# A change to a kernel

A Trainium2 kernel in raw Bass. Each change is traced through the code before it is run; then its result is given, and at the end why.

## The inputs

From the reference program:

~~~python
D_MODEL = 1024
BATCH = 1
SEQ = 1024
DEPTH = 1
HEAD_DIM = 64
SWA_HEADS = 8
SWA_KV_HEADS = 2
SWA_WINDOW = 128
DSA_HEADS = 8
DSA_KV_RANK = 128
IDX_HEADS = 8
IDX_DIM = 64
IDX_TOPK_MAX = 256
DSA_QBLOCK = 128
REL_BUCKETS = 32
REL_MAX_DIST = 128
N_SELF_HEADS = SWA_HEADS + DSA_HEADS
MEM_LEN = 256
MEM_HEADS = 4
MEM_HEAD_DIM = D_MODEL // MEM_HEADS
D_FF = 4 * D_MODEL
DN_ALPHA = (2.0 * DEPTH) ** 0.25
DN_BETA = (8.0 * DEPTH) ** -0.25
LN_EPS = 1e-5
NEG_INF = -1e30
IN_SPLITS = (SWA_HEADS * HEAD_DIM,
             SWA_KV_HEADS * HEAD_DIM,
             SWA_KV_HEADS * HEAD_DIM,
             DSA_HEADS * HEAD_DIM,
             DSA_KV_RANK,
             IDX_HEADS * IDX_DIM,
             IDX_DIM,
             IDX_HEADS)
D_IN = sum(IN_SPLITS)
MIX_WIDTH = (SWA_HEADS + DSA_HEADS) * HEAD_DIM
GRID_W = 64
CTX_LEN = 256
N_MIXERS = 2
M_HEADS = 4
M_DV = D_MODEL // M_HEADS
M_DK = M_DV // 2
M_CHUNK = 128
F_GROUPS = 8
F_GROUP_DIM = D_MODEL // F_GROUPS
def setup_inputs(seed=0):
    out = dict(first_inputs(seed))
    for name, value in second_inputs(seed + 1).items():
        if name != "x":
            out[name + "_2"] = value
    return out
def setup_inputs(seed=0):
    import zlib
    import numpy as np
    out = dict(_drawn_inputs(seed))
    spreads = {}
    factors = {'b_in': 4.199,
     'swa_sinks': 22.079,
     'dsa_kv_norm_g': 6.282,
     'idx_k_ln_g': 5.163,
     'idx_k_ln_b': 8.0,
     'b_o': 2.748,
     'xa_bq': 52.223,
     'xa_bkv': 4.273,
     'xa_bo': 2.711,
     'b_up': 3.939,
     'b_down': 2.961,
     'ffn_conv_b_2': 7.803}
    for name, (base, spread) in spreads.items():
        noise = np.random.default_rng([zlib.crc32(name.encode()), seed]).standard_normal(out[name].shape)
        drawn = base * np.exp(spread * noise) if base else spread * noise
        out[name] = __import__('jax').numpy.asarray(drawn.astype(out[name].dtype))
    for name, factor in factors.items():
        out[name] = (out[name] * factor).astype(out[name].dtype)
    return out
~~~

## The kernel

This version passes the check below. Parts that the changes do not touch are left out, as marked.

~~~python
from contextlib import ExitStack
import numpy as np
import concourse.bass as bass
from concourse import mybir
F32 = mybir.dt.float32
F32R = mybir.dt.float32r
BF16 = mybir.dt.bfloat16
I32 = mybir.dt.int32
ALU = mybir.AluOpType
ACT = mybir.ActivationFunctionType
AX = mybir.AxisListType
P = 128
D = 1024
T = 1024
NT = T // P
KC = D // P
MEM = 256
# ... lines 18 to 31 left out
BW = 512
# ... lines 33 to 36 left out
MISC = 2 * P + DH + NH
# ... lines 38 to 45 left out
def bases(*stages):
    at, out = 0, {}
    for name, n in stages:
        out[name] = at
        at += n
# ... lines 51 to 61 stand in the diff
BITS = 32
FIRST_ROUNDS = (1,) * 8 + (2,) * 9 + (1,) * 6
PLACES = ("first", "out", "query0", "banded", "ix0", "ix1", "turned", "ada", "query1")
# ... lines 65 to 117 left out
def build_program(nc, I, out):
    with ExitStack() as ctx:
# ... lines 120 to 130 left out
        x_d = nc.dram_tensor("x_scratch", (P, NT * D), F32, kind="Internal").ap()
        XR, XR_r = sb_twice("x_rows", [P, NT, D])
# ... lines 133 to 135 left out
        Q, Q_r = sb_twice("wide", [P, 8, T])
        ROW = sb("rows", [P, 3, D])
# ... lines 138 to 144 left out
        st = sb("stats", [P, 32, 6])
        mv = sb("mean_var", [P, 32, 2])
# ... lines 147 to 149 left out
        PS = ctx.enter_context(nc.psum_tensor("psum", [P, 8, BW], F32))
# ... lines 151 to 167 left out
        stf = st[:, :, :].rearrange("p a b -> p (a b)")
# ... lines 169 to 173 left out
        misc = view(R, 9216, (NT, MISC))
# ... lines 175 to 216 left out
        memT = view(R, 2048, (KC, MEM))
        xkT = view(R, 4096, (KC, MEM))
        xv = view(R, 6144, (2, D))
# ... lines 220 to 225 left out
        WLO = [view(w, 0, (4 * BW,)) for w in WBr_f]
        WHI = [view(w, 4 * BW, (4 * BW,)) for w in WBr_f]
        X_HI = XT_r
# ... lines 229 to 232 left out
        X_LO3 = view(R_r, 0, (KC, T))
        X_LO0 = [view(R_r, at + k * T, (T,)) for at, ks in ((0, 4), (8192, 4)) for k in range(ks)]
        Q_HI, Q_LO = X_HI, X_LO1
        HALF = BW // 2
# ... lines 237 to 240 left out
        NC = NT
# ... lines 242 to 302 left out
        def s(name):
            if name not in S:
                S[name] = sem(name)
            return S[name]
        f_ready, f_free, t_ready, t_free = s("f_ready"), s("f_free"), s("t_ready"), s("t_free")
# ... lines 308 to 313 left out
        fine = []
        blocks = []
        def block_of(pieces, done_sem, done_at):
            blocks.append((pieces, done_sem, done_at))
        part = {}
        def split_block_of(pieces, k, n, done_sem, done_at):
            part[len(blocks)] = (k, n)
            fine.append(len(blocks))
            block_of(pieces, done_sem, done_at)
# ... lines 323 to 352 left out
        def mi_tile(t):
            return FT["mif"] + t if t < 4 else TT["misc"] + t - 4
        WO0 = len(blocks)
        def fine_blocks(w, sem_, at, tiles):
# ... lines 357 to 363 stand in the diff
                         (FT if ds_ is f_ready else TT)[name] + tiles * (j + 1))
# ... lines 365 to 371 stand in the diff
            for j in range(2):
                block_of([None, None], f_ready, FT["up"] + 8 * g + 4 * j + 4)
            for j in range(2):
                block_of([None], t_ready, TT["down"] + 16 * g + (8 * j + 8 if g < N_UP - 1 else 16))
        assert UP0 % 2 == 0
        M0 = len(blocks)
        m_w = I["m_in_w_2"][0]
        for name, a0, n, ds_, tiles in (("ck", 512, 1, t_ready, 2), ("cv", 1024, 2, t_ready, 2)):
# ... lines 380 to 386 left out
        for i, (a0, done, at) in enumerate(((1024, t_ready, TT["mv"] + 4), (1024 + BW, t_ready, TT["mv"] + 8), (512, f_ready, FT["mkf"] + 4))):
            for q in range(2):
                part[len(blocks)] = (4, BW)
                fine.append(len(blocks))
                block_of([m_w[BW * q:BW * q + BW, a0:a0 + BW].rearrange("(k p) n -> p k n", p=P)],
                         done if q else s("m_half"), at if q else i + 1)
        def m_tile(i, t):
            if t < 4:
# ... lines 395 to 401 stand in the diff
        N_G = (N_CH - 6) // 4
        for n in (0, 3, 3, 1, 1) + (3, 3, 3, 3, 1, 1) * N_G + (3, 3, 3, 1, 1):
            block_of([None] * n, f_ready, 0)
# ... lines 405 to 411 left out
        def split_count(b):
            return fine.index(b) + 1 + (4 * N_UP if b >= UP0 else 0)
        def loaded(b):
            return 16 * sum(len(p) for i, (p, _, _) in enumerate(blocks[:b + 1]) if i % 2 == b % 2)
        CTX_STEPS = [(c if d == 0 else 1 - c, d) for c in range(2) for d in range(2)]
        X_STEPS = [(c if d == 0 else NC - 1 - c, d) for c in range(NC) for d in range(2)]
        block = ctx.enter_context(nc.Block())
# ... lines 419 to 425 stand in the diff
            def load(b):
                if b >= 2:
                    sp.wait_ge(blocks[b - 2][1], blocks[b - 2][2])
                if b in fine:
                    for piece in blocks[b][0]:
                        a, z, src = piece if b < WO0 else (0, cut(WRAW[b % 2], b).shape[2], piece)
# ... lines 432 to 440 left out
            for b in range(WO0):
                load(b)
                if b == 3:
                    sp.dma_start(QB_RAW.rearrange("p (k n) -> p k n", k=KC), cols_of(w_in_w, 768, 768 + HALF)).then_inc(s("qb_in"), 16)
                if b == 1:
                    sp.wait_ge(f_free, FT["vb"] + 2)
# ... lines 447 to 455 left out
            sp.wait_ge(f_ready, FT["qb0b"] + 2)
# ... lines 457 to 474 left out
            sp.dma_start(vrow, I["xa_bkv"][0, D:2 * D].partition_broadcast(P)).then_inc(s("mem_in"), 16)
# ... lines 476 to 480 left out
            for gi in range(2):
                for d in range(2):
                    a = 3072 + 8 * d + 4 * gi
                    sp.dma_start(GW[:, :, 64 * gi + 32 * d:64 * gi + 32 * d + 4], cols_of(m_w, a, a + 4)).then_inc(s("gw_in"), 16)
# ... lines 485 to 490 stand in the diff
                    sp.dma_start(WRAW[j].rearrange("p (k n) -> p k n", k=KC), I["w_up"][0][:, bass.ds(g * BW + 256 * j, 256)]
                                 .rearrange("(k p) n -> p k n", p=P)).then_inc(w_in[j], 16)
# ... lines 493 to 497 left out
                                 .rearrange("(k p) n -> p k n", p=P)).then_inc(w_in[j], 16)
# ... lines 499 to 505 stand in the diff
            for j in range(4):
# ... lines 507 to 516 left out
            for h in range(2):
                sp.dma_start(XRf[:, 4 * D * h:4 * D * h + 4 * D], x_d[:, 4 * D * h:4 * D * h + 4 * D]).then_inc(s("x_back"), 16)
# ... lines 519 to 521 left out
            for t in range(NT // 2):
                sp.wait_ge(s("x_new"), t + 1)
                sp.dma_start(x_d[:, D * t:D * t + D], XR[:, t, :]).then_inc(s("x_out2"), 16)
# ... lines 525 to 528 left out
            sp.wait_ge(t_ready, down0)
# ... lines 530 to 536 left out
            with sp.Fori(0, N_G) as g:
                sp.wait_ge(t_ready, g * 16 + (down0 + 8))
                load_up(g, 3, WRAW[0], w_in[0])
                sp.wait_ge(t_ready, g * 16 + (down0 + 16))
# ... lines 541 to 549 left out
            sp.wait_ge(t_ready, down0 + 16 * N_G + 8)
            load_up(N_G, 3, WRAW[0], w_in[0])
            sp.wait_ge(t_ready, down0 + 16 * N_G + 16)
# ... lines 553 to 559 left out
            sp.dma_start(XRf[:, 0:4 * D], x_d[:, 0:4 * D]).then_inc(s("x_back2"), 16)
            for t in range(NT):
                sp.wait_ge(s("x_new"), NT + t + 1)
                sp.dma_start(out[0, t * P:t * P + P, :], XR[:, t, :]).then_inc(s("out_done"), 16)
            sp.wait_ge(s("out_done"), 16 * NT)
        @block.tensor
        def _(pe):
            def bank(n):
                if n >= 4:
                    pe.wait_ge(f_free, n - 3)
                return PS[:, n % 4, :]
            def bank_t(n):
                if n >= 4:
                    pe.wait_ge(t_free, n - 3)
                return PS[:, 4 + n % 4, :]
            def transposes(name, src, ready, ready_at, halves=range(2)):
                for h in halves:
                    pe.wait_ge(ready, ready_at(h))
# ... lines 578 to 593 left out
            def gemm_t(n0, w, x=XT, tiles=NT, a=0, z=BW, kc=KC):
                for t in range(tiles):
# ... lines 596 to 599 left out
                    m.then_inc(t_ready, 1)
            def product(o, terms, first=True, last=True):
                for i, ((a_hi, a_lo), (b_hi, b_lo)) in enumerate(terms):
                    pe.matmul(o, lhsT=a_hi, rhs=b_hi, start=(first and i == 0), stop=False)
                    pe.matmul(o, lhsT=a_hi, rhs=b_lo, start=False, stop=False)
                    m = pe.matmul(o, lhsT=a_lo, rhs=b_hi, start=False, stop=(last and i == len(terms) - 1))
                return m
            def pair(v_hi, v_lo, *at):
                return v_hi[at], v_lo[at]
            W_UP = [[w[i].rearrange("p (k n) -> p k n", k=KC) for w in (WHI, WLO)] for i in range(2)]
            W_DOWN = [[w[i].rearrange("p (k n) -> p k n", k=4) for w in (WHI, WLO)] for i in range(2)]
            every = slice(None)
# ... lines 612 to 625 stand in the diff
                return WB[b % 2]
            pe.wait_ge(s("relb_in"), 32)
            for g in range(2):
                o = bank(FT["vb"] + g)
# ... lines 630 to 644 left out
            pe.wait_ge(f_free, FT["qa1"])
# ... lines 646 to 652 left out
            pe.wait_ge(f_free, FT["qa2"])
# ... lines 654 to 667 left out
            for q, (k0, k1) in enumerate(MI_K):
                split_weights(MI0 + q)
                w = [cut(v[(MI0 + q) % 2], MI0 + q) for v in (WHI, WLO)]
                for t in range(NT):
# ... lines 672 to 678 left out
                    if q == 2:
                        m.then_inc(f_ready if t < 4 else t_ready, 1)
# ... lines 681 to 684 left out
                column_tile(FT["qb1"] + f, QB0 + f // 2, f % 2, 1)
            for f in range(2):
                column_tile(FT["qb0a"] + f, QB0, f, 0)
            pe.wait_ge(s("ck_ready"), 2)
            for i, src in ((0, cR), (2, ikn)):
                for h in range(2):
                    o = bank(FT["ckT"] + i + h)
                    for j in range(4):
                        m = pe.transpose(o[:, j * P:j * P + P], src[:, 4 * h + j, :], ident[:, :])
# ... lines 694 to 700 stand in the diff
                if h >= 2:
                    pe.wait_ge(s("ix0_e"), h - 1)
# ... lines 703 to 706 left out
            pe.wait_ge(t_free, TT["wo"])
# ... lines 708 to 765 left out
            def sparse_logits(g):
# ... lines 767 to 775 left out
                L = (ORDER[n] + 1) * P
# ... lines 777 to 812 left out
            for n, i in A_SLOTS:
# ... lines 814 to 819 left out
                for place in ("first", "out", "query0", "banded"):
# ... lines 821 to 825 left out
                    sparse_values(g - 2)
                for place in ("ix1", "turned", "ada", "query1"):
# ... lines 828 to 834 stand in the diff
                for i in range(2):
                    for t in range(2):
                        m = pe.transpose(o[:, (2 * i + t) * P:(2 * i + t) * P + P], memR[:, t, (k + i) * P:(k + i) * P + P], ident[:, :])
                m.then_inc(f_ready, 1)
            pe.wait_ge(f_free, FT["xk"])
            for j in range(2):
                gemm_f("xk", FT["xk"] + 4 * j, weights(WO0 + 4 + j), range(4), x=memT, halves=1, width=MEM)
            for j in range(2):
                gemm_t(TT["xv"] + 2 * j, weights(WO0 + 6 + j), x=memT, tiles=2)
            transposes("xt1", XR, s("ln_done"), lambda h: NT + 4 * h + 4)
            pe.wait_ge(f_free, FT["xq"])
# ... lines 846 to 854 left out
            pe.wait_ge(f_free, FT["xq"] + 16)
            pe.wait_ge(t_free, TT["xo"])
# ... lines 857 to 864 left out
            for i in range(NT + 1):
                t, b0 = i - 1, 4 + 2 * ((i - 1) % 2)
# ... lines 867 to 879 left out
                if i >= 1:
                    pe.wait_ge(s("x_te"), t + 1)
                    for h in range(XH):
                        for dd in range(2):
                            for mt in range(2):
                                m = pe.matmul(PS[:, b0 + h // 2, ((h % 2) * 2 + dd) * P:((h % 2) * 2 + dd) * P + P],
                                              lhsT=xv[:, mt, (2 * h + dd) * P:(2 * h + dd) * P + P],
                                              rhs=XPT[:, t % 2, (2 * h + mt) * P:(2 * h + mt) * P + P],
# ... lines 888 to 894 stand in the diff
                for j in range(2):
                    pe.wait_ge(s("w_lo"), g * 4 + (F1 + 1 + j))
                    for f in range(2):
                        for h in range(2):
                            n = FT["up"] + 4 * j + 2 * f + h
                            pe.wait_ge(f_free, g * 8 + (n - 3))
                            product(PS[:, n % 4, :], [(pair(*W_UP[j], every, k, slice(f * P, f * P + P)),
                                                       pair(X_HI, X_LO1, every, k, slice(h * BW, h * BW + BW))) for k in range(KC)]
                                    ).then_inc(f_ready, 1)
            def down1(g, j, t, n):
                pe.wait_ge(t_free, g * 16 + (n - 3))
                product(PS[:, 4 + n % 4, :], [(pair(H_HI, H_LO, every, k, slice(t * P, t * P + P)),
                                               pair(*W_DOWN[j], every, k, every)) for k in range(4)]).then_inc(t_ready, 1)
            with pe.Fori(0, N_UP - 1) as g:
                up1(g)
                for j in range(2):
                    pe.wait_ge(s("w_lo"), g * 4 + (F1 + 3 + j))
# ... lines 912 to 917 left out
            pe.wait_ge(s("w_lo"), G * 4 + (F1 + 3))
            for i, (t, j) in enumerate(LAST_TILES):
                if i in (0, 8):
                    pe.wait_ge(s("hidden1"), G * 8 + (11 + i // 8))
                if i == 4:
                    pe.wait_ge(s("w_lo"), G * 4 + (F1 + 4))
# ... lines 924 to 931 left out
            pe.wait_ge(f_free, FT["cg"])
# ... lines 933 to 1019 left out
            gemm_t(TT["ck"], weights(M0), x=hcT, tiles=2)
            transposes("xtm", XR, s("xr_norm"), lambda h: 4 * h + 4)
            pe.wait_ge(f_free, FT["mg"])
            gates("mg", XT, 2, BW)
            for j in range(2):
                gemm_t(TT["cv"] + 2 * j, weights(M0 + 1 + j), x=hcT, tiles=2)
            pe.wait_ge(s("v_one"), 1)
            pe.wait_ge(t_free, TT["mv"])
# ... lines 1028 to 1042 left out
            def token_tiles(i, q, tiles):
                pe.wait_ge(s("w_lo"), split_count(MV0 + 2 * i + q))
                w = W_DOWN[(MV0 + 2 * i + q) % 2]
                for t in tiles:
# ... lines 1047 to 1053 left out
                    if q == 1:
                        m.then_inc(f_ready if t < 4 else t_ready, 1)
# ... lines 1056 to 1060 left out
            for h in range(MH):
                for half in range(2):
                    pe.wait_ge(t_free, TT["mk"] + 4)
                    pe.wait_ge(f_free, FT["mkf"] + 4)
# ... lines 1065 to 1068 left out
            pe.wait_ge(f_free, FT["yT"])
            gate_columns(NC, 0, 1)
            pe.wait_ge(t_free, TT["mout"])
            pe.wait_ge(s("v_one"), 2)
            pe.wait_ge(s("x_whole"), NT)
            scan()
            pe.wait_ge(s("m_h"), 16)
            pe.wait_ge(s("m_cu"), 80)
# ... lines 1077 to 1083 stand in the diff
                for j in range(4):
                    m = pe.transpose(o[:, j * P:j * P + P], XN[:, 4 * h + j, k * P:k * P + P], ident[:, :])
                m.then_inc(f_ready, 1)
            def up2_tile(o, part, h, buf):
                return product(o, [(pair(*W_UP[buf], every, k, slice(part * P, part * P + P)),
                                    (X_HI[:, k, h * BW:h * BW + BW], X_LO2[h][:, k, :])) for k in range(KC)])
            def up2(g, c, buf, at):
                pe.wait_ge(s("w_lo"), g * 6 + at)
                for m_ in range(4):
                    n = FT["up2"] + 4 * c + m_
                    pe.wait_ge(f_free, g * 16 + (n - 3))
                    up2_tile(PS[:, n % 4, :], m_ // 2, m_ % 2, buf).then_inc(f_ready, 1)
            def first_up2(n, part, h):
                up2_tile(bank(n), part, h, 1).then_inc(f_ready, 1)
# ... lines 1098 to 1104 left out
            pe.wait_ge(s("w_lo"), F2 + 1)
# ... lines 1106 to 1116 left out
            def down2(g, c0, n_k, bufs, at, base):
                pe.wait_ge(s("hidden"), g * 4 + (c0 + n_k + 2))
                for j in range(2):
                    pe.wait_ge(s("w_lo"), g * 6 + (at + j))
                    for t in range(NT):
                        n = base + 8 * j + t
                        pe.wait_ge(t_free, g * 16 + (n - 3))
                        product(PS[:, 4 + n % 4, :], terms2(t, range(n_k), c0, bufs[j])).then_inc(t_ready, 1)
# ... lines 1125 to 1136 left out
            pe.wait_ge(s("w_lo"), E0 + 4)
# ... lines 1138 to 1151 left out
        def _(act):
            own = [0]
            def mark(ins):
                ins.then_inc(own_act, 1)
                own[0] += 1
# ... lines 1157 to 1178 left out
            def layer_norm(i, beside=None):
                for t in range(NT + 1):
                    if t < NT:
                        tile_root(i, t)
                    if t >= 1:
                        act.wait_ge(s("ln_half"), NT * i + t)
                        act.activation(XR[:, t - 1, :], XR[:, t - 1, :], ACT.Copy, scale=rs[:, t - 1:t]).then_inc(s("ln_scaled"), 1)
                    if beside:
                        beside(t)
# ... lines 1188 to 1284 left out
            def empty_shared(job):
# ... lines 1286 to 1310 left out
                else:
                    n, part = job[1] // 3, job[1] % 3
# ... lines 1313 to 1316 left out
            L = (ORDER[FIRST] + 1) * P
# ... lines 1318 to 1323 left out
            for n, i in A_SLOTS:
# ... lines 1325 to 1334 left out
                if 0 <= g < NH * NT:
                    L = (ORDER[n] + 1) * P
# ... lines 1337 to 1510 left out
            act.wait_ge(f_free, FT["xtm"] + 16)
# ... lines 1512 to 1545 left out
            def new_rows(t):
# ... lines 1547 to 1550 left out
                act.activation(sdv[:, u:u + 1], ve[:, u:u + 1], ACT.Sqrt, bias=eps_col, scale=1.0 / D).then_inc(s("x_sd"), 1)
            def scale_rows(t):
                act.wait_ge(s("x_rs"), t + 1)
                act.activation(XN[:, t, :], XR[:, t, :], ACT.Copy, scale=rs[:, NT + t:NT + t + 1]).then_inc(s("xn_act"), 1)
            def modulated(i):
                k, n = i % KC, FT["xtf"] + (i if i < XF_UP else i + 1)
# ... lines 1557 to 1559 left out
                act.activation(XS[:, i % 4, :], PS[:, n % 4, :], ACT.Identity, bias=modc[:, 2, k:k + 1],
                               scale=modc[:, 3, k:k + 1]).then_inc(f_free, 1)
                if i >= 8 and i % 2 == 1:
# ... lines 1563 to 1569 stand in the diff
                act.wait_ge(s("st_v0"), NT * 4 + t + 1)
                act.activation(sdv[:, t:t + 1], ve[:, t:t + 1], ACT.Sqrt, bias=eps_col).then_inc(s("st_s0"), 1)
# ... lines 1572 to 1584 left out
            def first_chunk2(n, dst, h):
                act.wait_ge(f_ready, n + 1)
                act.activation(dst[:, 0, BW * h:BW * h + BW], PS[:, n % 4, :], ACT.Copy).then_inc(f_free, 1)
# ... lines 1588 to 1598 left out
            def chunk2(g, c, split_next):
                act.wait_ge(s("hidden"), g * 4 + (c + 1))
                for m in range(4):
# ... lines 1602 to 1604 left out
                    act.activation(dst[:, c % 2, BW * (m % 2):BW * (m % 2) + BW], PS[:, n % 4, :], ACT.Copy).then_inc(f_free, 1)
# ... lines 1606 to 1624 left out
        def _(dve):
            own = [0]
            def mark(ins):
                ins.then_inc(own_dve, 1)
                own[0] += 1
# ... lines 1630 to 1644 left out
            def tile_stats(t, rows, eps, rms, c=0):
# ... lines 1646 to 1651 left out
                if rms:
                    mark(dve.tensor_tensor(ve[:, u:u + 1], mv[:, u, 0:1], mv[:, u, 0:1], ALU.mult))
                    settled()
                    dve.scalar_tensor_tensor(ve[:, u:u + 1], ve[:, u:u + 1], eps, mv[:, u, 1:2], ALU.add, ALU.add).then_inc(s(f"st_v{c}"), 1)
                else:
                    dve.tensor_scalar(ve[:, u:u + 1], mv[:, u, 1:2], eps, None, ALU.add).then_inc(s(f"st_v{c}"), 1)
# ... lines 1658 to 1662 left out
            def layer_norm(i, finish, beside=None):
                for t in range(NT + 1):
                    if t < NT:
                        finish(t)
                        tile_stats(t, XR[:, t, :], LN_EPS, False)
                    if t >= 1:
                        tile_rstd(i, t - 1)
                        dve.scalar_tensor_tensor(XR[:, t - 1, :], XR[:, t - 1, :], mv[:, t - 1, 0:1], ROW[:, 0, :],
                                                 ALU.subtract, ALU.mult).then_inc(s("ln_half"), 1)
                    if beside:
                        beside(t)
            rows2_v = s("rows2_in")
# ... lines 1675 to 1681 stand in the diff
                dve.tensor_tensor(XL0[h][:, k, :], PS[:, n % 4, :], XH0[h][:, k, :], ALU.subtract).then_inc(f_free, 1)
            def first_columns(t):
                for i in {6: range(2), 7: range(2, 5), 8: range(5, 8)}.get(t, ()):
                    x0_low(i)
            layer_norm(0, first_tile, first_columns)
# ... lines 1687 to 1689 left out
            for t in range(NT):
                n = mi_tile(t)
                dve.wait_ge(f_ready if t < 4 else t_ready, n + 1)
                dve.tensor_tensor(misc[:, t, :], PS[:, n % 4 if t < 4 else 4 + n % 4, 0:MISC], mrow, ALU.add).then_inc(f_free if t < 4 else t_free, 1)
            for t in range(NT):
                dve.wait_ge(f_free if t < 4 else t_free, mi_tile(t) + 1)
# ... lines 1696 to 1701 left out
            dve.tensor_scalar(ve[:, NT:2 * NT], mv[:, NT:2 * NT, 1], LN_EPS, None, ALU.add).then_inc(s("ln_stat"), 1)
# ... lines 1703 to 1809 left out
            for n, i in A_SLOTS:
                g, m = NH * n + i, n + 1
                if 0 <= g < NH * NT:
                    b = ORDER[n]
                    L = (b + 1) * P
                    dve.wait_ge(s("d_l"), g + 1)
                    near = slice(max(b - 1, 0) * P, L)
                    pair = PSf[:, 1024 * (g % 2):1024 * (g % 2) + L]
                    dve.tensor_tensor(pair[:, near], pair[:, near], bias[:, NH + i, (P if b == 0 else 0):], ALU.add).then_inc(s("d_lb"), 1)
                if 0 <= g < NH * NT:
                    dve.wait_ge(s("d_lb"), g + 1)
                    dve.tensor_reduce(nmd[:, i:i + 1], pair, AX.X, ALU.max, negate=True).then_inc(s("d_m"), 1)
# ... lines 1822 to 1838 left out
                if 0 <= t < NT:
                    if t == 0:
                        dve.wait_ge(rows_in, 32 + 16)
                    dve.scalar_tensor_tensor(XR[:, t, :], XR[:, t, :], ALPHA, out_row, ALU.mult, ALU.add).then_inc(s("resid"), 1)
            for t in range(NT):
                v = (slice(None), slice(None), slice(t * P, t * P + P))
                dve.wait_ge(s("q_hi"), t + 1)
                dve.tensor_tensor(Q_LO[v], Q[v], Q_HI[v], ALU.subtract).then_inc(s("q_lo"), 1)
            def x_low(name, sem_, dst, scale=None):
                for h in range(2):
                    v = slice(BW * h, BW * h + BW)
                    for k in range(KC):
                        n = FT[name] + KC * h + k
                        dve.wait_ge(s(sem_), KC * h + k + 1)
                        if scale is None:
                            dve.tensor_tensor(dst[k][:, v], PS[:, n % 4, :], X_HI[:, k, v], ALU.subtract).then_inc(f_free, 1)
                        else:
                            dve.scalar_tensor_tensor(dst[k][:, v], PS[:, n % 4, :], scale(k), X_HI[:, k, v], ALU.mult,
                                                     ALU.subtract).then_inc(f_free, 1)
            def residual(i, name=None):
                dve.wait_ge(rows_in, 32 + 48 * (i + 1))
                for t in range(NT):
                    if name and t % 4 == 0:
                        dve.wait_ge(f_ready, FT[name] + 2 * t + 8)
# ... lines 1863 to 1881 stand in the diff
                    n = TT["xv"] + 2 * j + t
                    dve.wait_ge(t_ready, n + 1)
                    dve.tensor_tensor(xv[:, t, BW * j:BW * j + BW], PS[:, 4 + n % 4, :], vrow[:, BW * j:BW * j + BW],
                                      ALU.add).then_inc(t_free, 1)
            x_low("xt1", "x1_hi", X_LO0)
            residual(1, "xt1")
            for i in range(NT + 2):
# ... lines 1889 to 1894 left out
                if i >= 2:
# ... lines 1896 to 1901 left out
                    dve.tensor_tensor(Q_LO[q], v, Q_HI[q], ALU.subtract).then_inc(s("x_oe"), 1)
# ... lines 1903 to 1908 left out
            def mean_square(n, eps):
# ... lines 1910 to 1912 left out
                dve.scalar_tensor_tensor(ve[:, 0:n], ve[:, 0:n], eps, mv[:, 0:n, 1], ALU.add, ALU.add).then_inc(s("ln_stat"), 1)
# ... lines 1914 to 1930 left out
            for t in range(2):
                ins = dve.tensor_scalar(ctxR[:, t, :], ctxR[:, t, :], rs[:, t:t + 1], None, ALU.mult)
                if t == 0:
# ... lines 1934 to 1943 stand in the diff
            def split_hidden(g):
                for m in range(8):
                    dve.wait_ge(s("squared"), g * 8 + (m + 1))
                    at = (slice(None), m // 2, slice(BW * (m % 2), BW * (m % 2) + BW))
# ... lines 1948 to 1950 left out
            def add_down(g, m):
                dve.wait_ge(t_ready, g * 16 + (TT["down"] + m + 1))
                v = XR[:, m % 8, BW * (m // 8):BW * (m // 8) + BW]
                dve.tensor_tensor(v, v, PS[:, 4 + (TT["down"] + m) % 4, :], ALU.add).then_inc(t_free, 1)
# ... lines 1955 to 1960 left out
            def finish_down(t):
                at = TT["down"] + 16 * G
                for i, (t2, j) in enumerate(LAST_TILES):
                    if i not in LAST_ADDS[t]:
                        continue
                    dve.wait_ge(t_ready, at + i + 1)
                    v = XR[:, t2, BW * j:BW * j + BW]
                    dve.tensor_tensor(v, v, PS[:, 4 + (at + i) % 4, :], ALU.add).then_inc(t_free, 1)
                dve.wait_ge(t_free, at + LAST_ADDS[t][-1] + 1)
# ... lines 1970 to 1976 left out
            for t in range(NT):
                dve.wait_ge(s("ln_done"), 3 * NT + t + 1)
                stats(t, XR[:, t, :], 2)
# ... lines 1980 to 1986 stand in the diff
                x = v[32 * d:32 * d + 4, c * P:c * P + P]
                return x[:, ::-1] if d else x
# ... lines 1989 to 2007 left out
            def gates_max(steps, MM, first, last):
                for k in range(first, last, 2):
# ... lines 2010 to 2013 left out
                    for e, (c, d) in enumerate(steps[k:k + 2]):
                        last = c * P + (0 if d else P - 1)
# ... lines 2016 to 2047 left out
            def scan():
                for j, (c, d) in enumerate(X_STEPS):
# ... lines 2050 to 2076 left out
                    first = (d == 0) == (c < NC // 2)
# ... lines 2078 to 2092 left out
            def state_step(i, d, h):
# ... lines 2094 to 2101 left out
                last = h * P + (0 if d else P - 1)
# ... lines 2103 to 2146 left out
            def keys(name, dst, tiles):
                for t in range(tiles):
                    n = TT[name] + t
                    dve.wait_ge(t_ready, n + 1)
                    dve.scalar_tensor_tensor(dst[:, t, :], PS[:, 4 + n % 4, :], DK ** -0.5, krow, ALU.mult, ALU.add).then_inc(t_free, 1)
            def values(name, dst, tiles):
                for j in range(2):
                    for t in range(tiles):
                        n = TT[name] + tiles * j + t
                        dve.wait_ge(t_ready, n + 1)
                        dve.tensor_tensor(dst[:, t, 2 * j:2 * j + 2, 0:DV], PS[:, 4 + n % 4, :].rearrange("p (a b) -> p a b", a=2),
                                          ROW[:, 2, BW * j:BW * j + BW].rearrange("p (a b) -> p a b", a=2), ALU.add).then_inc(t_free, 1)
# ... lines 2159 to 2176 left out
            def m_bank(i, t):
                n = m_tile(i, t)
                dve.wait_ge(f_ready if t < 4 else t_ready, n + 1)
                return PS[:, n % 4 if t < 4 else 4 + n % 4, :]
            for i in range(2):
                for t in range(NT):
                    dve.tensor_tensor(VV[:, t, 2 * i:2 * i + 2, 0:DV], m_bank(i, t).rearrange("p (a b) -> p a b", a=2),
                                      ROW[:, 2, BW * i:BW * i + BW].rearrange("p (a b) -> p a b", a=2),
                                      ALU.add).then_inc(f_free if t < 4 else t_free, 1)
            for t in MK_LAST:
                dve.scalar_tensor_tensor(KK[:, t, :], m_bank(2, t), DK ** -0.5, krow, ALU.mult, ALU.add).then_inc(f_free if t < 4 else t_free, 1)
# ... lines 2188 to 2194 left out
            def gate_row(rows_at):
                dve.wait_ge(rows2_v, rows_at)
                mark(dve.tensor_tensor(ROW[:, 0, :], ROW[:, 0, :], ROW[:, 1, :], ALU.add))
                settled()
                mark(dve.tensor_tensor(ROW[:, 0, :], ROW[:, 0, :], ROW[:, 2, :], ALU.mult))
                settled()
            def branch_scale(i, t):
# ... lines 2202 to 2219 stand in the diff
                dve.reciprocal(rs[:, NT + t:NT + t + 1], sdv[:, NT + t:NT + t + 1]).then_inc(s("x_rs"), 1)
            def scale_rows(t):
                dve.wait_ge(s("x_rs"), t + 1)
                dve.tensor_scalar(XN[:, t, :], XR[:, t, :], rs[:, NT + t:NT + t + 1], None, ALU.mult).then_inc(s("xn_dve"), 1)
            def split_columns(i):
                h, k = i // KC, i % KC
                hi = X_HI[:, k, BW * h:BW * h + BW]
                dve.wait_ge(f_free, FT["xtf"] + (i if i < XF_UP else i + 1) + 1)
# ... lines 2228 to 2230 left out
                    mark(dve.tensor_copy(hi, XS[:, i % 4, :]))
                    settled()
# ... lines 2233 to 2244 stand in the diff
                    new_rstd(t - 3)
            new_rstd(5)
# ... lines 2247 to 2263 left out
            def add_down2(g, n, t, j):
                dve.wait_ge(t_ready, g * 16 + (n + 1))
                v = Q[:, t, BW * j:BW * j + BW]
                dve.tensor_tensor(v, v, PS[:, 4 + n % 4, :], ALU.add).then_inc(t_free, 1)
            def convolve2(g, c):
                dve.wait_ge(f_free, g * 16 + (FT["up2"] + 4 * c + 4))
# ... lines 2270 to 2322 left out
                pool.tensor_tensor(WLO[buf][:, 0:width], WRAW[buf][:, 0:width], WHI[buf][:, 0:width], ALU.subtract).then_inc(s("w_lo"), 1)
# ... lines 2324 to 2344 left out
            pool.tensor_tensor(WLO[QB0 % 2][:, :], QB_RAW, WHI[QB0 % 2][:, :], ALU.subtract).then_inc(s("w_lo"), 1)
# ... lines 2346 to 2452 left out
            pool.tensor_tensor(WLO[1][:, :], G0_RAW, WHI[1][:, :], ALU.subtract).then_inc(s("w_lo"), 1)
# ... lines 2454 to 2516 left out
~~~

## The check

Each version is built for the chip and then run in the instruction-level simulator with its race detector on. The run must end, and the outputs must be finite and agree with the reference within bounds. A version can fail by a data race, a semaphore race, a deadlock, NaN or inf, wrong values, a read of memory that it has not written, or a refusal by the build. The simulator fills memory that was never written with NaN and refuses most reads of bytes that still belong to an earlier tile.

## Change 1, to the kernel above

~~~diff
--- before.py
+++ after.py
@@ -51,11 +51,11 @@
     out["end"] = at
     return out
 FT = bases(("vb", 2), ("xt0a", 8), ("qa1", 3), ("xt0b", 8), ("qa2", 5), ("iq", 8), ("ka", 2), ("ukT", 1),
-           ("mif", 4), ("qb1", 4), ("qb0a", 2), ("ckT", 4), ("qb0b", 2), ("memT", 4), ("xk", 8), ("xt1", 16), ("xq", 16), ("xt2", 16),
+           ("mif", 4), ("qb1", 4), ("qb0a", 2), ("ckT", 4), ("qb0b", 2), ("wof", 8), ("memT", 4), ("xk", 8), ("xt1", 16), ("xq", 16), ("xof", 8), ("xt2", 16),
            ("up", 64), ("ctxT", 4), ("cg", 1), ("xtm", 16), ("mg", 2), ("mq", 8), ("mvf", 8), ("mkf", 4), ("kT", 8),
-           ("yT", 16), ("xtf", 16), ("up2", 88))
-TT = bases(("misc", 4), ("wo", 32), ("xv", 4), ("xo", 32), ("down", 128), ("ck", 2), ("cv", 4),
-           ("mv", 8), ("mk", 4), ("mout", 32), ("down2", 96))
+           ("yT", 16), ("moutf", 8), ("xtf", 16), ("up2", 88))
+TT = bases(("misc", 4), ("wo", 8), ("xv", 4), ("xo", 8), ("down", 128), ("ck", 2), ("cv", 4),
+           ("mv", 8), ("mk", 4), ("mout", 8), ("down2", 96))
 ORDER = (1, 0, 7, 6, 5, 4, 3, 2)
 FIRST = 2
 A_SLOTS = [(n, i) for n in range(-1, NT + 1) for i in range(NH) if NH * n + i <= NH * NT + 2]
@@ -357,7 +357,19 @@
             for j in range(4):
                 fine.append(len(blocks))
                 block_of([cols_of(w, 256 * j, 256 * j + 256)], sem_, at + tiles * (j + 1))
-        fine_blocks(I["w_o"][0], t_ready, TT["wo"], 8)
+        HALVES = {}
+        def half_blocks(w, name):
+            for j in range(2):
+                for q in range(2):
+                    part[len(blocks)] = (4, BW)
+                    fine.append(len(blocks))
+                    if q == 0:
+                        HALVES[len(blocks)] = len(HALVES) + 1
+                    block_of([w[BW * q:BW * q + BW, BW * j:BW * j + BW].rearrange("(k p) n -> p k n", p=P)],
+                             t_ready if q else s("k_half"), TT[name] + 4 * j + 4 if q else len(HALVES))
+        def out_tile(name, j, t):
+            return FT[name + "f"] + 4 * j + t if t < 4 else TT[name] + 4 * j + t - 4
+        half_blocks(I["w_o"][0], "wo")
         for name, w, a0, n, ds_, tiles in (("xk", "xa_wkv", 0, 2, f_ready, 4), ("xv", "xa_wkv", D, 2, t_ready, 2)):
             for j in range(n):
                 block_of([(0, BW, cols_of(I[w][0], a0 + BW * j, a0 + BW * j + BW))], ds_,
@@ -365,7 +377,7 @@
         XQ0 = len(blocks)
         fine_blocks(I["xa_wq"][0], f_ready, FT["xq"], 4)
         XO0 = len(blocks)
-        fine_blocks(I["xa_wo"][0], t_ready, TT["xo"], 8)
+        half_blocks(I["xa_wo"][0], "xo")
         UP0 = len(blocks)
         N_UP = FF // BW
         for g in range(N_UP):
@@ -395,7 +407,7 @@
                 return FT["mvf"] + 4 * i + t
             return TT["mv"] + 4 * i + t - 4
         MO0 = len(blocks)
-        fine_blocks(I["m_out_w_2"][0], t_ready, TT["mout"], 8)
+        half_blocks(I["m_out_w_2"][0], "mout")
         G0 = len(blocks)
         assert G0 % 2 == 1
         N_CH = FF2 // P
@@ -419,7 +431,7 @@
         @block.sync
         def _(sp):
             for t in range(NT):
-                sp.dma_start(XR[:, t, :], I["x"][0, t * P:t * P + P, :]).then_inc(s(f"x_in{t}"), 16)
+                sp.dma_start(XR[:, t, :], I["x"][0, t * P:t * P + P, :]).then_inc(s(f"x_tile{t}"), 16)
                 if t == 1:
                     for i, v in enumerate((I["ln_emb_g"], I["ln_emb_b"])):
                         sp.dma_start(ROW[:, i, :], v.partition_broadcast(P)).then_inc(rows_in, 16)
@@ -485,6 +497,7 @@
                     sp.dma_start(gb[32 * d:32 * d + 4, gi:gi + 1], I["m_in_b_2"][0, a:a + 4].rearrange("(p c) -> p c", c=1)).then_inc(s("gw_in"), 16)
             load(XO0 + 2)
             load(XO0 + 3)
+            sp.wait_ge(s("k_half"), HALVES[XO0 + 2])
             with sp.Fori(0, N_UP) as g:
                 for j in range(2):
                     sp.wait_ge(t_ready, g * 16 + (TT["down"] - 8 + 8 * j))
@@ -499,7 +512,7 @@
             load(M0)
             for t in range(NT):
                 sp.wait_ge(s("ln_done"), 3 * NT + t + 1)
-                sp.dma_start(x_d[:, D * t:D * t + D], XR[:, t, :]).then_inc(s(f"x_kept{t}"), 16)
+                sp.dma_start(x_d[:, D * t:D * t + D], XR[:, t, :]).then_inc(s(f"x_tile{t}"), 16)
             for b in range(M0 + 1, MO0):
                 load(b)
             sp.wait_ge(blocks[MK0][1], blocks[MK0][2])
@@ -612,14 +625,26 @@
             def split_weights(b):
                 pe.wait_ge(s("w_lo"), split_count(b))
                 return W_UP[b % 2]
-            def product_t(n0, b0, x_hi, x_lo, ready=None):
-                for j in range(4):
-                    w = split_weights(b0 + j)
-                    for t in range(NT):
-                        if j == 0 and ready:
-                            ready(t)
-                        product(bank_t(n0 + 8 * j + t)[:, 0:HALF], [(pair(x_hi, x_lo, every, k, slice(t * P, t * P + P)),
-                                                                     pair(*w, every, k, every)) for k in range(KC)]).then_inc(t_ready, 1)
+            def product_t(name, b0, x_hi, x_lo, ready=None):
+                for j in range(2):
+                    for q in range(2):
+                        b = b0 + 2 * j + q
+                        pe.wait_ge(s("w_lo"), split_count(b))
+                        w = W_DOWN[b % 2]
+                        for t in range(NT):
+                            n = out_tile(name, j, t)
+                            if q == 0:
+                                o = bank(n) if t < 4 else bank_t(n)
+                                if j == 0 and ready:
+                                    ready(t)
+                            else:
+                                o = PS[:, n % 4 if t < 4 else 4 + n % 4, :]
+                            m = product(o, [(pair(x_hi, x_lo, every, 4 * q + k, slice(t * P, t * P + P)), pair(*w, every, k, every))
+                                            for k in range(4)], first=(q == 0), last=(q == 1))
+                            if q == 1:
+                                m.then_inc(f_ready if t < 4 else t_ready, 1)
+                        if q == 0:
+                            m.then_inc(s("k_half"), 1)
             def weights(b):
                 assert b not in fine
                 pe.wait_ge(w_in[b % 2], loaded(b))
@@ -694,7 +719,7 @@
                     m.then_inc(f_ready, 1)
             for f in range(2):
                 column_tile(FT["qb0b"] + f, QB0 + 1, f, 0)
-            pe.wait_ge(f_free, FT["memT"])
+            pe.wait_ge(f_free, FT["wof"])
             b = ORDER[FIRST]
             for h in range(NH):
                 hp = slice(DH * (h % 2), DH * (h % 2) + DH)
@@ -828,7 +853,7 @@
                     job(place)
             for b in U_COUNT:
                 pe.wait_ge(u_free[b], U_COUNT[b])
-            product_t(TT["wo"], WO0, Q_HI, Q_LO, lambda t: pe.wait_ge(s("q_lo"), t + 1))
+            product_t("wo", WO0, Q_HI, Q_LO, lambda t: pe.wait_ge(s("q_lo"), t + 1))
             pe.wait_ge(s("mem_in"), 32)
             for k in range(0, KC, 2):
                 o = bank(FT["memT"] + k // 2)
@@ -888,7 +913,7 @@
                                               start=(mt == 0), stop=(mt == 1))
                     m.then_inc(s("x_o"), 1)
             pe.wait_ge(s("x_oe"), NT)
-            product_t(TT["xo"], XO0, Q_HI, Q_LO)
+            product_t("xo", XO0, Q_HI, Q_LO)
             transposes("xt2", XR, s("ln_done"), lambda h: 2 * NT + 4 * h + 4)
             pe.wait_ge(f_free, FT["up"])
             def up1(g):
@@ -1077,7 +1102,7 @@
             pe.wait_ge(s("o_pre"), 16)
             transposes("yT", Q, s("o_y"), lambda h: 1)
             pe.wait_ge(f_free, FT["xtf"])
-            product_t(TT["mout"], MO0, X_HI, X_LO3)
+            product_t("mout", MO0, X_HI, X_LO3)
             def turn_rows(i):
                 h, k = i // KC, i % KC
                 o = bank(FT["xtf"] + (i if i < XF_UP else i + 1))
@@ -1563,7 +1588,7 @@
                     act.wait_ge(f_free, n + 1)
                     act.activation(X_HI[:, k, BW:2 * BW], XS[:, i % 4, :], ACT.Copy).then_inc(s("xf_hia"), 1)
             act.wait_ge(s("g0_in"), 48)
-            act.wait_ge(t_ready, TT["mout"] + 24)
+            act.wait_ge(s("k_half"), HALVES[MO0 + 2])
             act.activation(WHI[1][:, :], G0_RAW, ACT.Copy).then_inc(s("w_hi"), 1)
             act.wait_ge(s("eps_ok"), 1)
             for t in range(NT):
@@ -1675,7 +1700,7 @@
             def first_tile(t):
                 if t == 1:
                     dve.wait_ge(rows_in, 32)
-                dve.wait_ge(s(f"x_in{t}"), 16)
+                dve.wait_ge(s(f"x_tile{t}"), 16)
             def x0_low(i):
                 h, k, n = i // KC, i % KC, x0_tile(i)
                 dve.wait_ge(s("x0_hi"), i + 1)
@@ -1863,19 +1888,18 @@
                     dve.scalar_tensor_tensor(XR[:, t, :], XR[:, t, :], ALPHA, ROW[:, 2, :], ALU.mult,
                                              ALU.add).then_inc(s("resid"), 1)
             def add_tile(name, i, j, t):
-                n = TT[name] + 8 * j + t
+                n = out_tile(name, j, t)
+                ready, free = (f_ready, f_free) if t < 4 else (t_ready, t_free)
                 dve.wait_ge(s("resid"), NT * i + t + 1)
-                dve.wait_ge(t_ready, n + 1)
-                v = XR[:, t, HALF * j:HALF * j + HALF]
-                ins = dve.tensor_tensor(v, v, PS[:, 4 + n % 4, 0:HALF], ALU.add)
-                ins.then_inc(t_free, 1)
-                if j == 3:
-                    dve.wait_ge(t_free, n + 1)
+                dve.wait_ge(ready, n + 1)
+                v = XR[:, t, BW * j:BW * j + BW]
+                dve.tensor_tensor(v, v, PS[:, n % 4 if t < 4 else 4 + n % 4, :], ALU.add).then_inc(free, 1)
+                if j == 1:
+                    dve.wait_ge(free, n + 1)
             dve.wait_ge(rows_in, 32 + 48)
-            for j in range(3):
-                for t in range(NT):
-                    add_tile("wo", 0, j, t)
-            layer_norm(1, lambda t: add_tile("wo", 0, 3, t))
+            for t in range(NT):
+                add_tile("wo", 0, 0, t)
+            layer_norm(1, lambda t: add_tile("wo", 0, 1, t))
             dve.wait_ge(s("mem_in"), 32)
             for j in range(2):
                 for t in range(2):
@@ -1934,10 +1958,9 @@
                     mark(ins)
                 else:
                     ins.then_inc(s("ctx_rows"), 1)
-            for j in range(3):
-                for t in range(NT):
-                    add_tile("xo", 1, j, t)
-            layer_norm(2, lambda t: add_tile("xo", 1, 3, t))
+            for t in range(NT):
+                add_tile("xo", 1, 0, t)
+            layer_norm(2, lambda t: add_tile("xo", 1, 1, t))
             x_low("xt2", "x_hi", [X_LO1[:, k, :] for k in range(KC)])
             residual(2, "xt2")
             dve.wait_ge(s("resid"), 3 * NT)
@@ -1980,7 +2003,7 @@
             mean_square(NT, RMS_EPS)
             rstd(NT, 3)
             for t in range(NT):
-                dve.wait_ge(s(f"x_kept{t}"), 16)
+                dve.wait_ge(s(f"x_tile{t}"), 32)
                 dve.tensor_scalar(XR[:, t, :], XR[:, t, :], rs[:, t:t + 1], None, ALU.mult).then_inc(s("xr_norm"), 1)
             g = slice(0, GR)
             def piece(v, c, d):
@@ -2202,18 +2225,19 @@
                 tile_rstd(i, t)
                 dve.scalar_tensor_tensor(Q[:, t, :], Q[:, t, :], rs[:, t:t + 1], ROW[:, 0, :], ALU.mult, ALU.mult).then_inc(s("b_norm"), 1)
             def copy_out(j, t):
-                n, at = TT["mout"] + 8 * j + t, slice(HALF * j, HALF * j + HALF)
-                dve.wait_ge(t_ready, n + 1)
-                mark(dve.bn_stats(st[:, 4 * t + j, :], PS[:, 4 + n % 4, 0:HALF]))
-                dve.tensor_tensor(Q[:, t, at], PS[:, 4 + n % 4, 0:HALF], ROW[:, 0, at], ALU.mult).then_inc(t_free, 1)
+                n, at = out_tile("mout", j, t), slice(BW * j, BW * j + BW)
+                b = n % 4 if t < 4 else 4 + n % 4
+                dve.wait_ge(f_ready if t < 4 else t_ready, n + 1)
+                mark(dve.bn_stats(st[:, 2 * t + j, :], PS[:, b, :]))
+                dve.tensor_tensor(Q[:, t, at], PS[:, b, :], ROW[:, 0, at], ALU.mult).then_inc(f_free if t < 4 else t_free, 1)
             def branch_stats(t):
                 settled()
-                mark(dve.bn_aggr(mv[:, t, :], stf[:, 24 * t:24 * t + 24]))
+                mark(dve.bn_aggr(mv[:, t, :], stf[:, 12 * t:12 * t + 12]))
                 settled()
                 dve.tensor_scalar(ve[:, t:t + 1], mv[:, t, 0:1], mv[:, t, 0:1], mv[:, t, 1:2], ALU.mult, ALU.add).then_inc(s("st_v0"), 1)
             def add_gated(t):
                 tile_rstd(4, t)
-                dve.wait_ge(t_free, TT["mout"] + 24 + t + 1)
+                dve.wait_ge(f_free if t < 4 else t_free, out_tile("mout", 1, t) + 1)
                 dve.scalar_tensor_tensor(XR[:, t, :], Q[:, t, :], rs[:, t:t + 1], XR[:, t, :], ALU.mult, ALU.add).then_inc(s("x_new"), 1)
             def new_rstd(t):
                 dve.wait_ge(s("x_sd"), t + 1)
@@ -2233,12 +2257,11 @@
                 dve.tensor_tensor(X_LO2[h][:, k, :], XS[:, i % 4, :], hi, ALU.subtract).then_inc(s("xf_lo"), 1)
             x_low("yT", "y_hi", [X_LO3[:, k, :] for k in range(KC)], scale=lambda k: cols[:, COLS["m_norm"][0] + k:COLS["m_norm"][0] + k + 1])
             gate_row(80)
-            for j in range(3):
-                for t in range(NT):
-                    copy_out(j, t)
+            for t in range(NT):
+                copy_out(0, t)
             dve.wait_ge(s("x_back"), 32)
             for t in range(NT):
-                copy_out(3, t)
+                copy_out(1, t)
                 branch_stats(t)
                 add_gated(t)
                 if t >= 3:
~~~

### Trace

1. The diff, in order.
- FT gains "wof", "xof" and "moutf" (8 each). TT "wo", "xo" and "mout" shrink from 32 to 8.
- `half_blocks` replaces `fine_blocks` for the three output weights: 2 column halves by 2 row halves, with `k_half`, `HALVES` and `out_tile`.
- `x_in{t}` and `x_kept{t}` merge into `x_tile{t}`.
- sp gains a `k_half` wait before the up loop.
- `product_t` now runs over all eight PSUM banks in two passes.
- The first-logits wait moves from FT["memT"] to FT["wof"].
- The three `product_t` calls change arguments only.
- ACT waits on `k_half` before writing `WHI[1]`.
- `add_tile`, its loops, `copy_out`, `branch_stats` and `add_gated` use width 512 and both counters.

2. Bases. In FT, "wof" begins where "memT" did. "xof" sits after "xq", and "moutf" sits between "yT" and "xtf". Hence FT["moutf"] = FT["yT"] + 16 and FT["xtf"] = FT["yT"] + 24. All insertions are 8, so bank residues mod 4 hold; 32 becoming 8 also keeps the TT residues.

3. `half_blocks`. The value `len(HALVES) + 1` is evaluated before insertion: wo gives 1 and 2, xo gives 3 and 4, mout gives 5 and 6. The done value `len(HALVES)` is then read after insertion, so it is the same number. Each matrix still makes four blocks, so buffer parity is kept. A block is [128, 4, 512], or 2048 elements, as large as [128, 8, 256]. Rows BW*q + 128*k match x chunk `4 * q + k`. The weights match.

4. `product_t`, name wo. For j=0, q=0, tiles t=0..3 take four F banks and t=4..7 take four T banks, all distinct. q=0 opens with start=True. q=1 has start=False and closes with stop=True. By the Trainium skill's PSUM page, the first matmul clears the bank's bits and the later ones accumulate. No other group opens in the bank between the passes. The last q=0 matmul carries `k_half`; matmuls complete in program order (Trainium skill, TensorE page), so 1 covers all of block WO0. For j=1, `bank(n)` waits for f_free n-3, which is the free of the same bank's j=0 tile. This closes.

5. Does wo write F banks 0..3 under live logits? At j=0, t=0, `ready(0)` waits q_lo >= 1, and DVE issues that after its whole A_SLOTS loop. PE has also passed its `u_free` waits. ACT's last read of the logits stands in left-out lines, so nothing can be held against it.

6. Are f_free increments from wof and memT ordered? DVE frees wof j=1. No printed DVE line frees memT, and PE has no wait for f_free >= FT["memT"] before `bank(FT["memT"] + k // 2)`, only n-3. ACT would be the freeing engine, but its lines 1337 to 1510 are left out. If ACT frees memT after its `layer_norm(1)`, the st_v waits order it behind `add_tile`. If it frees earlier, the counts may mix. This stays open and rests on unseen lines.

7. xo. Before it stands `pe.wait_ge(f_free, FT["xq"] + 16)`, which equals FT["xof"], and everything before xof can supply it. DVE frees xof, and DVE's `x_low` frees xt2. Then the sp loop: at g=0, j=0 the wait is TT["down"] - 8 = TT["xo"], now too early for block XO0+2, but the added `k_half` >= 4 covers it. At g=0, j=1 it is TT["down"], the end of xo. This closes.

8. `x_tile{t}`. The input load brings 16, which DVE awaits in `first_tile`. The scratch store comes after `ln_done` > 3*NT, far later, and brings 32, awaited as 32. The two increments are ordered, so the reuse is sound.

9. mout on PE. The printed order is:
`transposes("yT", Q, s("o_y"), lambda h: 1)`
`pe.wait_ge(f_free, FT["xtf"])`
`product_t("mout", MO0, X_HI, X_LO3)`
Can f_free reach FT["xtf"] there? The F tiles issued so far end with yT's sixteen, freed by `x_low("yT", ...)`. Each tile contributes one to f_free, because `bank(n)` and `f_ready >= n + 1` use absolute numbers. The counter therefore stops at FT["yT"] + 16 = FT["moutf"]. The wait asks for FT["moutf"] + 8.

10. Who could bring the missing eight? They are the frees of the moutf tiles, by DVE in `copy_out` for t < 4: `dve.wait_ge(f_ready if t < 4 else t_ready, n + 1)`, then `then_inc(f_free ...)`. For j=0, t=0, n is FT["moutf"], so f_ready must reach FT["moutf"] + 1. Only `product_t`'s q=1 pass, which follows the PE wait, raises it. PE waits for DVE and DVE waits for PE. Before the change no tiles lay between yT and xtf, so the wait named the end of yT. A look for another source: the xtf tiles are transposed only after `product_t`, and scan runs earlier. Nothing supplies eight.

11. Remaining mout lines. `add_gated` waits for `out_tile("mout", 1, t) + 1` on the matching counter. Stats for tile t use slots 2t and 2t+1, six floats each, so 12*t..12*t+12 is right. ACT waits `k_half` >= 6 before `WHI[1]`; G0 is odd, so MO0+2 is in buffer 1. These agree but are never reached.

12. Weighing. The possible counter mix at memT in step 6 comes earlier in time but depends on unseen ACT lines. The wait in step 9 fails on every schedule: PE stops before mout with f_free eight short, DVE stops in `copy_out(0, 0)`, and sp waits on x_new. The forecast is a hang.

Verdict before the run: it deadlocks (chance of passing: 3 in 100).

### Result

The version deadlocked.

~~~text
DeadlockException: Deadlock detected!
simulate(): machine quiescent with 31 timeline(s) still parked — deadlock:
  core 0 I-13523: parked on SemWait { wait: SyncWait { sync_type: semaphore, id: 105, ant_name: Some("w_in1"), wait_mode: sem_ge_imm, wait_value: Some(768), wait_reg: None }, receive_overhead_ns: 8 }
  core 0 I-17908: parked on SemWait { wait: SyncWait { sync_type: semaphore, id: 100, ant_name: Some("f_ready"), wait_mode: sem_ge_imm, wait_value: Some(261), wait_reg: None }, receive_overhead_ns: 7 }
[cut]
~~~

## Trying a fix

Steps 9 and 10 found it. Recounted, FT["moutf"] is 260 and FT["xtf"] 268; the park on `f_ready` 261 fits DVE in `copy_out(0, 0)`. `w_in1` 768 is a separate line; the message is cut. The wait must name the end of yT, 260.

~~~diff
--- before.py
+++ after.py
@@ -1102,5 +1102,5 @@
             pe.wait_ge(s("o_pre"), 16)
             transposes("yT", Q, s("o_y"), lambda h: 1)
-            pe.wait_ge(f_free, FT["xtf"])
+            pe.wait_ge(f_free, FT["moutf"])
             product_t("mout", MO0, X_HI, X_LO3)
             def turn_rows(i):
~~~

The sixteen frees of yT bring f_free to exactly FT["moutf"], so PE enters `product_t` with X_HI and X_LO3 complete. Later banks wait n - 3, which `copy_out` supplies, and the xtf frees come after `add_gated` on the first four tiles. The risk is the code never reached before: the split of G0 after `k_half`, the merged statistics and left-out waits near the G0 loads. Those printed lines agree, so a pass is likely. Chance of passing: 88 in 100.

The patched version passed the check.

The run confirms the forecast: with the wait at FT["moutf"], the code behind it, the G0 split and the merged statistics included, ran clean in the simulator; the patched version was not run on a chip. The patch cures the fault and gives up nothing, since the wait still covers all sixteen frees of yT. That the xtf frees follow `add_gated` rests partly on the left-out lines that call `turn_rows`.

## Why change 1 failed

PE waits for increments that only its own next call can cause. The rule is arithmetic from the code: a wait placed before a call may count only increments that can come without that call. By the Trainium skill's page on hangs, an unsatisfiable set of semaphore waits hangs a kernel, so a chip would stop too (not run). Before the change xtf followed yT directly, and its base was also the end of yT.

The trace in hindsight. The forecast was right. Steps 9 and 10 decided it.

Step 12's "sp waits on x_new" was a guess. Where sp loads the MO blocks is left out, and `load(MO0 + 2)` needs `k_half` 5, so an earlier stop is likely.

Step 5 left ACT's last logits read open, and step 6 left the freeing of memT open; both rested on left-out lines. The patched version has both unchanged and passed, which settles them for the simulator only.

To carry over. When tiles are inserted into a cumulative count table, recompute every wait that uses a later stage's base to mean "the previous stage is finished". Check that no increment it now needs comes from, or depends on, work that the waiting engine issues only after the wait.
